# A change to a kernel

A Trainium2 kernel in raw Bass. Each change is traced through the code before it is run; then its result is given, and at the end why.

## The inputs

From the reference program:

~~~python
D_MODEL = 1024
BATCH = 1
SEQ = 256
DEPTH = 1
A_HEADS = 8
A_HEAD_DIM = 64
A_WIDTH = A_HEADS * A_HEAD_DIM
IDX_HEADS = 4
IDX_DIM = 64
TOPK_MAX = 256
B_HEADS = 8
B_NOPE_DIM = 64
B_ROPE_DIM = 32
B_QK_DIM = B_NOPE_DIM + B_ROPE_DIM
B_V_DIM = 64
B_WIDTH = B_HEADS * B_V_DIM
Q_LORA = 256
KV_LORA = 128
ROPE_THETA = 10000.0
REL_BUCKETS = 32
REL_MAX_DIST = 128
N_BRANCHES = 2
D_FF = 4 * D_MODEL
Q_BLOCK = 128
EPS = 1e-6
NEG_INF = -1e30
IN_SIZES = (A_WIDTH, A_HEAD_DIM, A_HEAD_DIM, IDX_HEADS * IDX_DIM, IDX_DIM, IDX_HEADS,
            Q_LORA, KV_LORA, B_ROPE_DIM, N_BRANCHES * D_MODEL)
D_IN = sum(IN_SIZES)
DEPTH_2 = 2
N_MIXERS = 2
N_HEADS = 16
HEAD_DIM = 64
ATTN_WIDTH = N_HEADS * HEAD_DIM
A_KV_HEADS = 2
A_WINDOW = 128
B_KV_HEADS = 2
CMP_BLOCK = 32
CMP_STRIDE = 16
CMP_HIDDEN = 256
SEL_BLOCK = 64
SEL_TOPK = 16
SEL_LOCAL = 2
B_WINDOW = 512
REL_MAX_DIST_2 = 1024
D_FF_2 = -(-(8 * D_MODEL) // (3 * 256)) * 256
BLOCK_Q = 128
SEL_QCHUNK = 64
RMS_EPS = 1e-6
def setup_inputs(seed=0):
    out = dict(first_inputs(seed))
    for name, value in second_inputs(seed + 1).items():
        if name != "x":
            out[name + "_2"] = value
    return out
def setup_inputs(seed=0):
    import zlib
    import numpy as np
    out = dict(_drawn_inputs(seed))
    spreads = {}
    factors = {'b_gate': 8.0,
     'q_latent_norm_g': 8.0,
     'kv_latent_norm_g': 8.0,
     'mlp_norm_g': 3.018,
     'attn_norm_2': 3.616,
     'a_b_qkv_2': 4.778,
     'a_sinks_2': 4.181,
     'b_cmp_pos_2': 4.162}
    for name, (base, spread) in spreads.items():
        noise = np.random.default_rng([zlib.crc32(name.encode()), seed]).standard_normal(out[name].shape)
        drawn = base * np.exp(spread * noise) if base else spread * noise
        out[name] = jnp.asarray(drawn.astype(out[name].dtype))
    for name, factor in factors.items():
        out[name] = (out[name] * factor).astype(out[name].dtype)
    return out
~~~

## The kernel

This version passes the check below. Parts that the changes do not touch are left out, as marked.

~~~python
import math
from contextlib import ExitStack
import numpy as np
import concourse.bass as bass
from concourse import mybir
from concourse.alu_op_type import AluOpType as ALU
F32 = mybir.dt.float32
F32R = mybir.dt.float32r
BF16 = mybir.dt.bfloat16
I32 = mybir.dt.int32
ACT = mybir.ActivationFunctionType
AX = mybir.AxisListType
P = 128
T = 256
NT = T // P
D = 1024
KC = D // P
HD = 64
# ... lines 19 to 29 left out
EPS = 1e-6
# ... lines 31 to 38 left out
COL = {}
_at = 0
for _n, _k in VECS:
    COL[_n] = _at
# ... lines 43 to 81 left out
    slots, tiles, stage = [], [], {}
# ... lines 83 to 87 left out
        stage[name] = (len(slots), len(tiles))
    def plain(w, layer, kc0, kc, c0, cols, cuts=None):
# ... lines 90 to 130 left out
    for layer in range(2):
# ... lines 132 to 152 left out
SLOTS, TILES, STAGE = weight_slots()
def area(work, at, *shape):
    n = int(np.prod(shape))
    ap = work[:, at:at + n]
    names = "abcd"[:len(shape)]
    if len(shape) == 1:
        return ap
    return ap.rearrange(f"p ({' '.join(names)}) -> p {' '.join(names)}",
                        **{k: v for k, v in zip(names[1:], shape[1:])})
def build_program(nc, A, out):
    ctx = ExitStack()
    with ctx:
        def sb(name, shape, dt=F32, where=ctx):
            return where.enter_context(nc.sbuf_tensor(name, shape, dt))
        def sem(name):
            return ctx.enter_context(nc.semaphore(name))
# ... lines 169 to 173 left out
        bigc = area(big, 0, KC, T)
# ... lines 175 to 178 left out
        hh = sb("hh", [P, KC, T], F32R)
        hl = sb("hl", [P, KC, T], F32R)
        ident = sb("ident_sb", [P, P])
        ones = sb("ones", [P, P])
        cols = sb("cols", [P, NVEC + 32])
# ... lines 184 to 186 left out
        var = sb("var", [P, T])
        rstd = sb("rstd", [P, T])
        rtmp = sb("rtmp", [P, T])
# ... lines 190 to 213 left out
        eps = sb("eps_col", [P, 1])
# ... lines 215 to 220 stand in the diff
        s1.close()
# ... lines 222 to 251 left out
        qs = sb("qs", [P, 16, T], F32R, where=s6)
        kh = sb("kh", [P, 2, 2, T], F32R, where=s6)
# ... lines 254 to 279 left out
        vT = area(work, 20352, 4, T)
# ... lines 281 to 294 left out
        c_tmp = area(work, 21888, 3, 4 * 2 * NC)
# ... lines 296 to 301 stand in the diff
        consts = sem("consts_loaded")
# ... lines 303 to 307 left out
        hi_done = sem("tile_hi_done")
# ... lines 309 to 314 stand in the diff
        eps_in = sem("eps_written")
        pool_ready = sem("pool_constants")
        x_done = sem("x_chunk_done")
        x_part = sem("x_chunk_with_first_half")
        q_hi = sem("query_or_key_hi_done")
# ... lines 320 to 325 stand in the diff
        norm_done = sem("normalised")
        hh_done = sem("h_hi_done")
        h_done = sem("h_pair_done")
# ... lines 329 to 331 left out
        ev_act = sem("evacuated_by_act")
# ... lines 333 to 394 left out
        UNITS = []
# ... lines 396 to 414 left out
        for g in range(2):
            for w in range(2):
                for t in range(NT):
                    u = dict(name=("slc", "win")[w], t=t, nk=P * (t + 1), scale=HD ** -0.5, branch=1 + w, g=g,
# ... lines 419 to 421 left out
                             bias=lambda h, t=t, g=g: bias2[:, 8 * g + h, P * (1 - t):T])
                    u["first"] = w == 0
                    UNITS.append(u)
        for g in range(2):
            for t in range(NT):
                UNITS.append(dict(name="cmp", t=t, nk=NC, scale=HD ** -0.5, branch=0, g=g, first=False, y=4 * g,
# ... lines 428 to 430 left out
                                  bias=lambda h, t=t, g=g: biasC[:, t, :, 8 * g + h]))
# ... lines 432 to 449 left out
        def t_out(u, k):
            C, rows = (UNITS[u]["nk"] + P - 1) // P, min(P, UNITS[u]["nk"])
# ... lines 452 to 458 stand in the diff
               "ck", "cv", "xo1", "xo3"]
        ev = {n: (ev_act, i + 1) for i, n in enumerate(EVA)} | {n: (ev_dve, i + 1) for i, n in enumerate(EVD)}
        NORM = {}
        for i, n in enumerate(["attn", "mlp", "mid", "attn2_0", "ffn2_0", "attn2_1", "ffn2_1", "final"]):
            NORM[n] = i
        PAIR = {n: i for i, n in enumerate(n for n in NORM if n != "mid")}
        SUM_OF = {"mlp": "out", "mid": "ff2", "ffn2_0": "wo0", "attn2_1": "down0", "ffn2_1": "wo1", "final": "down1"}
        SUMMED = list(SUM_OF)
        SQ_AT, _n = {}, 0
# ... lines 468 to 481 stand in the diff
            H_AT[name], ND_AT[name] = _n, _m
            _n += 8 if name in LATE else 4
            _m += 0 if name in LATE else 4
        FF_NORM = {"ff1": "mlp", "gu0": "ffn2_0", "gu1": "ffn2_1"}
        NORM_G = {"attn": COL["attn_norm_g"], "mlp": COL["mlp_norm_g"], "attn2_0": COL["attn_norm_2"],
                  "ffn2_0": COL["ffn_norm_2"], "attn2_1": COL["attn_norm_2"] + 8, "ffn2_1": COL["ffn_norm_2"] + 8}
        LAST_HALF = {"out": 0, "wo0": KC, "wo1": KC}
# ... lines 489 to 494 stand in the diff
            return 2 + i % 2
        def x_ready(pe_or, name, fc):
            pe_or.wait_ge(x_done, 8 * RES[name] + fc + 1)
        fills = [0] * 8
        filled = {}
        @block.tensor
        def _(pe):
            released = {}
            def open_bank(b, reader):
                if b in released:
                    pe.wait_ge(*released[b])
                released[b] = reader
            def close_bank(mm, name, b):
                fills[b] += 1
                filled[name] = (full[b], fills[b])
                mm.then_inc(full[b], 1)
# ... lines 511 to 540 left out
            def to_rows(name, i, r0, width, b, ready):
                pe.wait_ge(*ready)
                open_bank(b, ev[name])
                r = slice(r0, r0 + width)
                for t in range(NT):
                    mm = pe.transpose(psum[b][:, width * t:width * t + width], vT[r, i, P * t:P * t + P], ident[r, r])
                close_bank(mm, name, b)
            def tile_ready(n, more=0):
                pe.wait_ge(lo_done, n + 1 + more)
            def half(b, j=0):
                return psum[b][:, T * j:T * j + T]
# ... lines 552 to 565 left out
            def variance(name, chunks, count, wait):
                b = 2
                open_bank(b, (var_done, wait))
                for k in range(count):
                    if k % 2 == 0 or name in ("cq", "ckv"):
                        yield k
# ... lines 572 to 578 stand in the diff
                    pe.wait_ge(sq_sum, SUM_AT[name] + BY_POOL[name] + 1)
                    pe.matmul(half(2), ones[:, :], bigc[:, 0, :], start=True, stop=False)
                    for i, k in enumerate(range(BY_POOL[name], KC)):
                        pe.wait_ge(squares, SQ_AT[name] + i + 1)
# ... lines 583 to 594 left out
            feature_tile(n, half(0), hh, hl, norm="attn").then_inc(tiles_done, 1)
# ... lines 596 to 792 left out
            def stage_loop(name, body):
                tpi, passes, rest, _ = LOOP[name]
                with pe.Fori(0, passes) as i:
                    body(i, ST[name], tpi * i)
                for p in range(rest):
                    body(passes + p, ST[name] + tpi * (passes + p), 0)
# ... lines 799 to 818 left out
            def down_tiles(i, n0, more, name):
# ... lines 820 to 833 left out
            stage_loop("ff1", lambda i, n0, more: up_tiles(i, n0, more, "ff1"))
# ... lines 835 to 847 stand in the diff
                    tile_ready(m)
                    open_bank(b, (x_part, KC * layer + fc + 1))
# ... lines 850 to 861 stand in the diff
                    scores(5)
                    transposes(4, (0, 1))
                    projected(8, 0, "sq6")
# ... lines 865 to 888 left out
                    first_half(6, 2)
# ... lines 890 to 908 stand in the diff
                    transposes(8, (2, 3))
                    scores(10)
                    pe.wait_ge(*ev["vslc"])
# ... lines 912 to 919 left out
                    def compressor(i):
                        kv, j = i // 4, i % 4
# ... lines 922 to 927 left out
                        for k in range(4):
                            jp = 4 * j + k
                            at = slice(2 * NC * jp, 2 * NC * (jp + 1))
# ... lines 931 to 1033 left out
        def _(act):
            ordered = [0]
            next_hi = [0]
            def step(ins):
                ordered[0] += 1
                ins.then_inc(act_seq, 1)
            def settled():
                act.wait_ge(act_seq, ordered[0])
# ... lines 1042 to 1047 left out
            def prefetch(n):
                while next_hi[0] <= min(n, len(TILES) - 1):
                    split_high(next_hi[0])
                    next_hi[0] += 1
            def tile(n):
                prefetch(n + 3)
                act.wait_ge(tiles_done, n + 1)
            def half(b, j=0):
                return psum[b][:, T * j:T * j + T]
# ... lines 1057 to 1077 left out
            def root(i):
                name, width = VARW[i - 1]
                act.wait_ge(*filled[f"var_{name}"])
                act.activation(rstd[:, :], half(2), ACT.Ln, scale=1.0 / width, bias=eps[:, :]).then_inc(ln_done, 1)
                act.wait_ge(ln_done, i)
                act.activation(rstd[:, :], rstd[:, :], ACT.Exp, scale=-0.5).then_inc(rstd_raw, 1)
# ... lines 1084 to 1088 left out
            def norm(name, wait):
                square_x(name, wait)
                root(VARI[name])
                if name not in ("mid", "final"):
                    high(name)
# ... lines 1094 to 1101 left out
            def both_halves(dst, src, bias=None):
                for i in range(2):
                    o = dst(slice(HD * i, HD * i + HD))
                    if bias is None:
                        ins = act.activation(o, src, ACT.Copy)
                    else:
                        ins = act.activation(o, src, ACT.Identity, bias=bias)
                return ins
# ... lines 1110 to 1192 left out
            def exps(u, k):
                U = UNITS[u]
# ... lines 1195 to 1229 left out
            def take_columns(u):
                U = UNITS[u]
# ... lines 1232 to 1282 left out
            def stage_loop(name, body):
                tpi, passes, rest, _ = LOOP[name]
                prefetch(ST[name] + 2)
                looping[0] = True
                with act.Fori(0, passes) as i:
                    body(i, ST[name], 32 * i, tpi * i)
                looping[0] = False
# ... lines 1290 to 1343 stand in the diff
                    take_transposed(5, 2)
# ... lines 1345 to 1368 left out
                    prefetch(ST["wo0"] + 10)
# ... lines 1370 to 1385 stand in the diff
                        ins.then_inc(ev_act, 1)
                    def compressor_high(kv):
                        act.wait_ge(x_pos, kv + 1)
                        act.activation(xch[:, kv, :], xc_raw[:, kv, :], ACT.Copy).then_inc(cx_hi, 1)
                    def compressed_rows(kv):
                        act.wait_ge(tiles_done, ST["cmp"] + 4 * kv + 4)
                        act.activation(craw[0:2 * NC, kv, :], half(0)[0:2 * NC, :], ACT.Copy).then_inc(ev_act, 1)
# ... lines 1393 to 1408 stand in the diff
                                   scale=-1.0).then_inc(g48_e, 1)
# ... lines 1410 to 1425 stand in the diff
                    compressor_rows(n + 13, 0)
# ... lines 1427 to 1516 left out
                name = f"gu{layer}"
# ... lines 1518 to 1524 stand in the diff
                act.activation(y_out[:, b // 2, 0:512], psum[4 + b][:, :], ACT.Copy).then_inc(ev_act, 1)
        @block.vector
        def _(dve):
            ordered = [0]
            next_lo = [0]
            def step(ins):
                ordered[0] += 1
                ins.then_inc(dve_seq, 1)
            def settled():
                dve.wait_ge(dve_seq, ordered[0])
# ... lines 1535 to 1538 left out
            def prefetch(n):
                while next_lo[0] <= min(n, len(TILES) - 1):
                    split_low(next_lo[0])
                    next_lo[0] += 1
            def tile(n):
                prefetch(n + 3)
                dve.wait_ge(tiles_done, n + 1)
            def half(b, j=0):
                return psum[b][:, T * j:T * j + T]
# ... lines 1548 to 1552 left out
            for b in range(4):
                dve.wait_ge(*filled[f"xT{b}"])
                dve.tensor_copy(x[:, 2 * b:2 * b + 2, :], psum[4 + b][:, :].rearrange("p (k t) -> p k t", k=2)).then_inc(x_done, 2)
# ... lines 1556 to 1573 stand in the diff
                    dve.wait_ge(hh_done, H_AT[name] + j + 1)
                    dve.tensor_tensor(hl[:, 2 * j:2 * j + 2, :], bigc[:, 2 * j:2 * j + 2, :],
                                      hh[:, 2 * j:2 * j + 2, :].bitcast(F32), ALU.subtract).then_inc(h_done, 1)
# ... lines 1577 to 1590 left out
            def key_steps(c):
                for t in range(NT):
                    if c:
                        dve.wait_ge(*filled[f"steps{c - 1}{t}"])
                    rows = 64 * (t + 1)
# ... lines 1596 to 1785 left out
                        ins = dve.tensor_tensor_reduce(out=s_buf[u % 2][:, h, 0:nk], in0=s_out(u, k)[:, j, :], in1=U["bias"](h),
                                                       scale=-U["scale"], scalar=-LOW1 if h8 is None else nsinks[:, h8:h8 + 1],
                                                       op0=ALU.add, op1=ALU.min, accum_out=mn[:, u % 3, h:h + 1])
# ... lines 1789 to 1901 left out
            def stage_loop(name, body):
                tpi, passes, rest, _ = LOOP[name]
                prefetch(ST[name] + 2)
                looping[0] = True
                with dve.Fori(0, passes) as i:
                    body(i, ST[name], tpi * i)
                looping[0] = False
                next_lo[0] = ST[name] + tpi * passes + 3
                for p in range(rest):
                    body(passes + p, ST[name] + tpi * (passes + p), 0)
# ... lines 1912 to 1939 left out
            def ff2_tiles(i, n0, more):
                for j in range(8):
                    split_low_ahead(n0 + j, more)
                for f in range(2):
# ... lines 1944 to 1978 stand in the diff
                            ins.then_inc(ev_dve, 1)
                def keys_low(w, src, first_hi, bias=None):
                    for g in range(2):
                        dve.wait_ge(q_hi, first_hi + g)
                        r = slice(HD * g, HD * g + HD)
                        for i in range(2):
                            o = kl[HD * i:HD * i + HD, w, g, :]
                            hi = kh[r, w, g, :].bitcast(F32)
# ... lines 1987 to 1994 left out
# ... lines 1995 to 2017 stand in the diff
                    prefetch(ST["wo0"] + 3)
# ... lines 2019 to 2032 left out
                else:
# ... lines 2034 to 2039 left out
                    def compressor_low(kv):
                        dve.wait_ge(cx_hi, 3 + kv)
                        dve.tensor_tensor(xcl[:, kv, :], xc_raw[:, kv, :], xch[:, kv, :].bitcast(F32), ALU.subtract)\
                           .then_inc(cx_done, 1)
                    def values_in_rows(w, b):
# ... lines 2045 to 2081 stand in the diff
                    prefetch(n + 18)
# ... lines 2083 to 2137 left out
                square_projection(f"wo{layer}", COL["a_b_o_2"] if layer == 0 else None)
                root(f"ffn2_{layer}", D)
                prefetch(ST[f"gu{layer}"] + 2)
# ... lines 2141 to 2147 stand in the diff
                dve.tensor_copy(y_out[:, b // 2, 512 * (b % 2):512 * (b % 2) + 512], psum[4 + b][:, :]).then_inc(ev_dve, 1)
        @block.gpsimd
        def _(pool):
# ... lines 2151 to 2189 left out
            def load_bias(w):
                each = P // COPIES
                for b in range(each):
                    src = bass.AP(tensor=tables.tensor, offset=tables.offset + w * 16 * COPIES * SPAN + 2 * P - b,
# ... lines 2194 to 2203 left out
            def hidden_loop(name):
# ... lines 2205 to 2209 left out
                if name != "ff1":
# ... lines 2211 to 2217 stand in the diff
                    pool.wait_ge(sq_one, k + one_at + 1)
                    pool.tensor_tensor(bigc[:, 0:1, :], bigc[:, 0:1, :], bigc[:, 1:2, :], ALU.add).then_inc(sq_sum, 1)
                    pool.wait_ge(sq_sum, k + SUM_AT[name] + 2)
# ... lines 2221 to 2278 left out
def kernel(**inputs):
# ... lines 2280 to 2283 left out
    for name, value in [*inputs.items(), *(("c_" + k, v) for k, v in CONST.items())]:
        a = np.ascontiguousarray(value)
        arrays[name + "_in"] = a
        A[name] = nc.dram_tensor(name + "_in", a.shape, mybir.dt.from_np(a.dtype), kind="ExternalInput").ap()
# ... lines 2288 to 2291 left out
~~~

## The check

Each version is built for the chip and then run in the instruction-level simulator with its race detector on. The run must end, and the outputs must be finite and agree with the reference within bounds. A version can fail by a data race, a semaphore race, a deadlock, NaN or inf, wrong values, a read of memory that it has not written, or a refusal by the build. The simulator fills memory that was never written with NaN and refuses most reads of bytes that still belong to an earlier tile.

## Change 1, to the kernel above

~~~diff
--- before.py
+++ after.py
@@ -215,6 +215,7 @@
         iw = sb("iw", [P, NT, 4])
         max8 = sb("max8", [P, 8])
         max8_free = sb("credit_place", [P, 1])
+        gain2 = sb("mid_and_attention_gain", [P, KC])
         W = 22912
         s1 = ExitStack()
         work = sb("work", [P, W], where=s1)
@@ -296,6 +297,8 @@
         y_out = area(work, 0, NT, D)
         xc_raw = area(work, 18304, 2, 16 * 2 * NC)
         rope_tmp = area(work, 16768, 4, MH * MR // 2)
+        scaled_q = [area(work, 10240, 4, T), area(work, 19264, 4, T)]
+        mid_rstd, mid_var, mid_tmp = (area(work, 11264 + T * i, T) for i in range(3))
         psum = [ctx.enter_context(nc.psum_tensor(f"bank{i}", [P, 512], F32)) for i in range(8)]
         tables = nc.dram_tensor("bias_tables", [2, 16, COPIES, SPAN], F32, kind="Internal").ap()
         x_loaded = sem("x_loaded")
@@ -309,6 +312,8 @@
         lo_done = sem("tile_lo_done")
         tiles_done = sem("tiles_done")
         full = [sem(f"bank_full{i}") for i in range(8)]
+        gain_in = sem("mid_and_attention_gain_ready")
+        scaled = sem("projection_times_root")
         act_seq = sem("act_order")
         dve_seq = sem("dve_order")
         pool_seq = sem("pool_order")
@@ -320,6 +325,7 @@
         squares = sem("squares_done")
         sq_one = sem("chunk_squared")
         sq_sum = sem("squares_summed")
+        mid_step = sem("chunk_times_gain_and_its_square")
         ln_done = sem("variance_log_done")
         var_done = sem("variance_done")
         rstd_raw = sem("rstd_started")
@@ -452,7 +458,7 @@
             return psum[T_BANK + k % 2][0:rows, 0:2 * C * P].rearrange("p (j c q) -> p j c q", j=2, c=C)
         EVA = (["ak", "iq0", "tables0", "tables1", "biasC", "iq1", "ik", "cq0", "cq1", "ckv", "krT", "aq0", "aq1", "aq2", "aq3",
                 "uq00", "uq01", "uq10", "uq11", "qT0", "qT1", "qT2", "qT3"]
-               + ["svT", "vslcT", "g48T", "vwinT", "kcmp", "vcmp", "craw0", "craw1", "chid", "xo0", "xo2"])
+               + ["kcmp", "vcmp", "craw0", "craw1", "chid", "xo0", "xo2"])
         EVD = ["cols", "oh_up", "av", "iw", "kr", "ukv00", "ukv01", "ukv10", "ukv11", "kT0", "kT1", "kT2", "kT3",
                "sq0", "sq1", "sq2", "sq3", "sk", "sq4", "sv", "sq5", "sq6", "sq7",
                "nq0", "nq1", "nq2", "nq3", "kslc", "kwin", "vslc", "nq4", "vwin", "g48", "nq5", "nq6", "nq7",
@@ -468,14 +474,14 @@
         BY_POOL = {name: 4 if name in ("ffn2_0", "ffn2_1") else 7 for name in SUMMED}
         for name in NORM:
             SQ_AT[name] = _n
-            _n += KC - BY_POOL[name] if name in SUMMED else 4
+            _n += {"mid": 2, "attn2_0": 0}.get(name, KC - BY_POOL[name] if name in SUMMED else 4)
         SUM_AT, _n = {}, 0
         for name in SUMMED:
             SUM_AT[name] = _n
-            _n += BY_POOL[name] + 1
+            _n += (BY_POOL[name] + 1) * (2 if name == "mid" else 1)
         VARW = [(n, {"cq": 256, "ckv": 128}.get(n, D)) for n in
                 ["attn", "cq", "ckv", "mlp", "mid", "attn2_0", "ffn2_0", "attn2_1", "ffn2_1", "final"]]
-        LATE = {"mlp": "out", "ffn2_0": "wo0", "ffn2_1": "wo1"}
+        LATE = {"mlp": "out", "attn2_0": "ff2", "ffn2_0": "wo0", "attn2_1": "down0", "ffn2_1": "wo1"}
         LATE_OF = {v: k for k, v in LATE.items()}
         H_AT, ND_AT, _n, _m = {}, {}, 0, 0
         for name in PAIR:
@@ -489,6 +495,13 @@
         RES = {"out": 1, "ff2": 2, "mid": 3, "wo0": 4, "down0": 5, "wo1": 6, "down1": 7}
         CHUNK0 = {"ff1": 0, "gu0": FF1 // P, "gu1": FF1 // P + FF2 // P}
         GLU0 = {"gu0": 3, "gu1": 3 + 3 * (FF2 // P)}
+        GAIN = {"attn2_0": gain2[:, :], "attn2_1": cols[:, NORM_G["attn2_1"]:NORM_G["attn2_1"] + KC]}
+        SCALED = ["sq0", "sq1", "sq2", "sq3", "sk", "sv", "sq4", "sq5", "sq6", "sq7",
+                  "nq0", "nq1", "nq2", "nq3", "kslc", "vslcT", "g48T", "kwin", "vwinT",
+                  "nq4", "nq5", "nq6", "nq7", "kcmp", "vcmp"]
+        sc = {name: (scaled, i + 1) for i, name in enumerate(SCALED)}
+        def scaled_at(name):
+            return scaled_q[SCALED.index(name) >= 10][:, SCALED.index(name) % 4, :]
         LOOP = {"ff1": (8, 3, 1, 1024), "ff2": (8, 3, 1, 256), "gu0": (8, 5, 0, 512), "gu1": (8, 5, 0, 512),
                 "down0": (4, 3, 1, 256), "down1": (4, 3, 1, 256)}
         def norm_var_bank(i):
@@ -572,7 +585,15 @@
                     mm = pe.matmul(half(b), ones[:, :], chunks[:, k, :], start=(k == 0), stop=(k == count - 1))
                 close_bank(mm, f"var_{name}", b)
             VAR = ["attn", "cq", "ckv", "mlp", "mid", "attn2_0", "ffn2_0", "attn2_1", "ffn2_1", "final"]
-            BUSY = {"attn": 12, "mlp": 0, "mid": 12, "attn2_0": 16, "ffn2_0": 0, "attn2_1": 20, "ffn2_1": 0, "final": 16}
+            BUSY = {"attn": 12, "mlp": 0, "ffn2_0": 0, "attn2_1": 0, "ffn2_1": 0, "final": 16}
+            def two_sums():
+                open_bank(2, (var_done, VAR.index("attn2_0") + 1))
+                for i, (acc, last) in enumerate(((0, 7), (2, 6))):
+                    pe.wait_ge(squares, SQ_AT["mid"] + i + 1)
+                    pe.matmul(half(2, i), ones[:, :], bigc[:, last, :], start=True, stop=False)
+                    pe.wait_ge(sq_sum, SUM_AT["mid"] + 2 * BY_POOL["mid"] + 1 + i)
+                    mm = pe.matmul(half(2, i), ones[:, :], bigc[:, acc, :], start=False, stop=True)
+                close_bank(mm, "var_mid", 2)
             def main_variance(name):
                 if name in SUMMED:
                     open_bank(2, (var_done, VAR.index(name) + 1))
@@ -835,13 +856,11 @@
             stage_loop("ff2", ff2_tiles)
             for b in range(2):
                 released[b] = (x_done, 8 * RES["ff2"] + 7 + b)
-            main_variance("mid")
             for layer in range(2):
-                main_variance(f"attn2_{layer}")
                 n = ST["qkv"] if layer == 0 else ST["nsa"]
                 def projected(j, b, name):
                     tile_ready(n + j)
-                    open_bank(b, ev[name])
+                    open_bank(b, sc[name])
                     feature_tile(n + j, half(b)[0:TILES[n + j][4], :], hh, hl, norm=f"attn2_{layer}" if j == 0 else None).then_inc(tiles_done, 1)
                 def first_half(fc, b):
                     m = ST[f"wo{layer}"] + fc
@@ -850,12 +869,14 @@
                     feature_tile(m, half(b), yh, yl, ready=(lambda k: (y_done, 6 + 4 * layer)) if fc == 0 else None)\
                         .then_inc(tiles_done, 1)
                 if layer == 0:
-                    for j in range(4):
-                        projected(j, j % 2, f"sq{j}")
+                    projected(0, 0, "sq0")
+                    two_sums()
+                    for j in range(1, 4):
+                        projected(j, (1, 3, 4)[j - 1], f"sq{j}")
                     projected(4, 0, "sk")
-                    projected(5, 1, "svT")
+                    projected(5, 1, "sv")
                     projected(6, 0, "sq4")
-                    to_rows("sv", 0, 0, P, 1, ev["svT"])
+                    to_rows("sv", 0, 0, P, 1, sc["sv"])
                     pe.wait_ge(*ev["sk"])
                     scores(4)
                     projected(7, 0, "sq5")
@@ -890,19 +911,21 @@
                     rows_to_columns(7)
                     first_half(7, 3)
                 else:
-                    for j in range(4):
-                        projected(j, j % 2, f"nq{j}")
+                    projected(0, 0, "nq0")
+                    main_variance("attn2_1")
+                    for j in range(1, 4):
+                        projected(j, (1, 3, 4)[j - 1], f"nq{j}")
                     projected(4, 6, "kslc")
                     projected(5, 7, "vslcT")
                     projected(6, 0, "g48T")
                     projected(7, 1, "kwin")
                     projected(8, 0, "vwinT")
-                    to_rows("vslc", 0, 0, P, 6, ev["vslcT"])
+                    to_rows("vslc", 0, 0, P, 6, sc["vslcT"])
                     pe.wait_ge(*ev["kslc"])
                     scores(8)
                     projected(9, 0, "nq4")
-                    to_rows("g48", 2, 0, 48, 1, ev["g48T"])
-                    to_rows("vwin", 1, 0, P, 6, ev["vwinT"])
+                    to_rows("g48", 2, 0, 48, 1, sc["g48T"])
+                    to_rows("vwin", 1, 0, P, 6, sc["vwinT"])
                     scores(9)
                     transposes(8, (0, 1))
                     projected(10, 0, "nq5")
@@ -1290,54 +1313,81 @@
                 next_hi[0] = ST[name] + tpi * passes + 3
                 for p in range(rest):
                     body(passes + p, ST[name] + tpi * (passes + p), 0, 0)
-            def only_splits(tpi):
+            def splits(stage):
+                late = {s: n for n, s in LATE.items() if n in GAIN}.get(stage)
                 def body(i, n0, turn, more):
-                    for j in range(tpi):
+                    for j in range(LOOP[stage][0]):
                         split_high_ahead(n0 + j, turn, more)
+                    if late is None:
+                        return
+                    for f in range(2):
+                        fc = bass.ds(2 * i + f, 1)
+                        act.wait_ge(x_done, 8 * RES[stage] + 2 * i + f + 1)
+                        act.activation(hh[:, fc, :], x[:, fc, :], ACT.Copy, scale=GAIN[late][:, fc]).then_inc(hh_done, 1)
                 return body
             stage_loop("ff1", lambda i, n0, turn, more: up_tiles(i, n0, turn, more, "ff1"))
-            stage_loop("ff2", only_splits(8))
-            norm("mid", 8 * RES["ff2"])
+            act.wait_ge(gain_in, 1)
+            act.preload_act_table_set("natural_log_exp_and_others")
+            stage_loop("ff2", splits("ff2"))
             for layer in range(2):
-                norm(f"attn2_{layer}", 8 * RES[("mid", "down0")[layer]])
                 n = ST[("qkv", "nsa")[layer]]
-                def query_high(m, j, b):
-                    tile(m)
+                if layer == 0:
+                    g = COL["final_norm_g"] + 7
+                    act.activation(bigc[:, 7, :], x[:, 7, :], ACT.Square).then_inc(squares, 1)
+                    act.activation(bigc[:, 6, :], x[:, 7, :], ACT.Square, scale=cols[:, g:g + 1]).then_inc(squares, 1)
+                    prefetch(n + 3)
+                    i = VARI["mid"]
+                    act.wait_ge(*filled["var_mid"])
+                    act.activation(mid_rstd, half(2), ACT.Ln, scale=1.0 / D, bias=eps[:, :]).then_inc(ln_done, 1)
+                    act.wait_ge(ln_done, i)
+                    act.activation(mid_rstd, mid_rstd, ACT.Exp, scale=-0.5).then_inc(rstd_raw, 1)
+                    act.wait_ge(var_done, i)
+                    act.activation(rstd[:, :], var[:, :], ACT.Ln).then_inc(ln_done, 1)
+                    act.wait_ge(ln_done, i + 1)
+                    act.activation(rstd[:, :], rstd[:, :], ACT.Exp, scale=-0.5).then_inc(rstd_raw, 1)
+                else:
+                    act.activation(bigc[:, 7, :], x[:, 7, :], ACT.Square).then_inc(squares, 1)
+                    prefetch(n + 3)
+                    root(VARI["attn2_1"])
+                def query_high(m, j):
+                    name = f"{'sn'[layer]}q{j}"
+                    prefetch(m + 3)
+                    act.wait_ge(*sc[name])
                     for e in range(2):
                         r = slice(HD * e, HD * e + HD)
                         if layer == 0:
                             bias = cols[r, COL["a_b_qkv_2"] + j:COL["a_b_qkv_2"] + j + 1]
-                            act.activation(qs[r, 2 * j + e, :], half(b)[r, :], ACT.Identity, bias=bias).then_inc(q_hi, 1)
+                            act.activation(qs[r, 2 * j + e, :], scaled_at(name)[r, :], ACT.Identity, bias=bias).then_inc(q_hi, 1)
                         else:
-                            act.activation(qs[r, 2 * j + e, :], half(b)[r, :], ACT.Copy).then_inc(q_hi, 1)
+                            act.activation(qs[r, 2 * j + e, :], scaled_at(name)[r, :], ACT.Copy).then_inc(q_hi, 1)
                 if layer == 0:
                     for j in range(4):
-                        query_high(n + j, j, j % 2)
-                    tile(n + 4)
+                        query_high(n + j, j)
+                    prefetch(n + 7)
+                    act.wait_ge(*sc["sk"])
                     for g in range(2):
                         r = slice(HD * g, HD * g + HD)
-                        both_halves(lambda o: kh[o, 0, g, :], psum[0][r, 0:T],
+                        both_halves(lambda o: kh[o, 0, g, :], scaled_at("sk")[r, :],
                                     cols[r, COL["a_b_qkv_2"] + 8:COL["a_b_qkv_2"] + 9]).then_inc(q_hi, 1)
-                    tile(n + 5)
-                    act.activation(vT[:, 0, :], psum[1][:, 0:T], ACT.Copy).then_inc(ev_act, 1)
-                    query_high(n + 6, 4, 0)
+                    prefetch(n + 8)
+                    query_high(n + 6, 4)
                     exps(4, 0)
                     exps(4, 1)
-                    query_high(n + 7, 5, 0)
+                    query_high(n + 7, 5)
                     exps(4, 2)
                     exps(4, 3)
                     sink_exp(4)
                     take_transposed(4, 0)
                     take_transposed(4, 1)
                     exps(5, 0)
-                    query_high(n + 8, 6, 0)
+                    query_high(n + 8, 6)
                     take_transposed(4, 2)
                     take_transposed(4, 3)
                     exps(5, 1)
                     exps(5, 2)
                     exps(5, 3)
                     sink_exp(5)
-                    query_high(n + 9, 7, 0)
+                    query_high(n + 9, 7)
                     take_transposed(5, 0)
                     take_transposed(5, 1)
                     exps(6, 0)
@@ -1370,16 +1420,20 @@
                     take_columns(7)
                 else:
                     for j in range(4):
-                        query_high(n + j, j, j % 2)
-                    def keys_high(m, w, b):
-                        tile(m)
+                        query_high(n + j, j)
+                    def keys_high(m, w):
+                        name = ("kslc", "kwin")[w]
+                        prefetch(m + 3)
+                        act.wait_ge(*sc[name])
                         for g in range(2):
-                            both_halves(lambda o: kh[o, w, g, :], psum[b][HD * g:HD * g + HD, 0:T]).then_inc(q_hi, 1)
+                            both_halves(lambda o: kh[o, w, g, :], scaled_at(name)[HD * g:HD * g + HD, :]).then_inc(q_hi, 1)
                     def compressor_rows(m, kv):
-                        tile(m)
+                        name = ("kcmp", "vcmp")[kv]
+                        prefetch(m + 3)
+                        act.wait_ge(*sc[name])
                         for g in range(2):
                             for a in range(2):
-                                src = psum[0][HD * g:HD * g + HD, a:a + 1]
+                                src = scaled_at(name)[HD * g:HD * g + HD, a:a + 1]
                                 src = bass.AP(tensor=src.tensor, offset=src.offset, ap=[src.ap[0], [2, 16], [16, NC]])
                                 dst = xc_raw[HD * a:HD * a + HD, kv, :].rearrange("p (j g c) -> p j g c", j=16, g=2)
                                 ins = act.activation(dst[:, :, g, :], src, ACT.Copy)
@@ -1393,16 +1447,12 @@
                     def exps_behind(u, *groups):
                         for k in groups:
                             exps(u, k)
-                    keys_high(n + 4, 0, 6)
-                    tile(n + 5)
-                    act.activation(vT[:, 0, :], psum[7][:, 0:T], ACT.Copy).then_inc(ev_act, 1)
-                    tile(n + 6)
-                    act.activation(vT[0:48, 2, :], psum[0][0:48, 0:T], ACT.Copy).then_inc(ev_act, 1)
-                    keys_high(n + 7, 1, 1)
-                    tile(n + 8)
-                    act.activation(vT[:, 1, :], psum[0][:, 0:T], ACT.Copy).then_inc(ev_act, 1)
+                    keys_high(n + 4, 0)
+                    prefetch(n + 9)
+                    keys_high(n + 7, 1)
+                    prefetch(n + 11)
                     exps_behind(8, 0, 1)
-                    query_high(n + 9, 4, 0)
+                    query_high(n + 9, 4)
                     exps_behind(8, 2, 3)
                     act.wait_ge(*filled["g48"])
                     act.activation(gate48[:, :, :], psum[1][:, 0:96].rearrange("p (t n) -> p t n", t=NT), ACT.Exp,
@@ -1410,16 +1460,16 @@
                     take_transposed(8, 0)
                     take_transposed(8, 1)
                     exps_behind(9, 0)
-                    query_high(n + 10, 5, 0)
+                    query_high(n + 10, 5)
                     take_transposed(8, 2)
                     take_transposed(8, 3)
                     exps_behind(9, 1, 2)
-                    query_high(n + 11, 6, 0)
+                    query_high(n + 11, 6)
                     exps_behind(9, 3)
                     take_transposed(9, 0)
                     take_transposed(9, 1)
                     exps_behind(10, 0)
-                    query_high(n + 12, 7, 0)
+                    query_high(n + 12, 7)
                     take_transposed(9, 2)
                     take_transposed(9, 3)
                     exps_behind(10, 1, 2, 3)
@@ -1518,7 +1568,9 @@
                 act.preload_act_table_set("sigmoid_and_others")
                 stage_loop(name, lambda i, n0, turn, more: up_tiles(i, n0, turn, more, name))
                 up_tiles(5, ST[name] + 40, 0, 0, name, 4)
-                stage_loop(f"down{layer}", only_splits(4))
+                if layer == 0:
+                    act.preload_act_table_set("natural_log_exp_and_others")
+                stage_loop(f"down{layer}", splits(f"down{layer}"))
             norm("final", 8 * RES["down1"])
             for b in (0, 2):
                 act.wait_ge(*filled[f"xo{b}"])
@@ -1556,18 +1608,20 @@
             dve.wait_ge(*filled["cols"])
             dve.tensor_copy(cols[:, :], psum[0][:, 0:NVEC + 32]).then_inc(ev_dve, 1)
             dve.wait_ge(*ev["cols"])
+            dve.tensor_tensor(gain2[:, :], cols[:, COL["final_norm_g"]:COL["final_norm_g"] + KC],
+                              cols[:, NORM_G["attn2_0"]:NORM_G["attn2_0"] + KC], ALU.mult).then_inc(gain_in, 1)
             VARN = {n: i + 1 for i, n in enumerate(["attn", "cq", "ckv", "mlp", "mid", "attn2_0", "ffn2_0", "attn2_1", "ffn2_1", "final"])}
             def root(name, width):
                 dve.wait_ge(ln_done, VARN[name])
                 dve.tensor_scalar(var[:, :], half(2), 1.0 / width, EPS, ALU.mult, ALU.add).then_inc(var_done, 1)
                 dve.wait_ge(rstd_raw, VARN[name])
-                step(dve.tensor_tensor(rtmp[:, :], rstd[:, :], rstd[:, :], ALU.mult))
+                refine(rstd[:, :], var[:, :], rtmp[:, :])
+            def refine(r, v, t):
+                step(dve.tensor_tensor(t, r, r, ALU.mult))
                 settled()
-                step(dve.scalar_tensor_tensor(out=rtmp[:, :], in0=rtmp[:, :], scalar=-0.5, in1=var[:, :],
-                                              op0=ALU.mult, op1=ALU.mult))
+                step(dve.scalar_tensor_tensor(out=t, in0=t, scalar=-0.5, in1=v, op0=ALU.mult, op1=ALU.mult))
                 settled()
-                step(dve.scalar_tensor_tensor(out=rstd[:, :], in0=rtmp[:, :], scalar=1.5, in1=rstd[:, :],
-                                              op0=ALU.add, op1=ALU.mult))
+                step(dve.scalar_tensor_tensor(out=r, in0=t, scalar=1.5, in1=r, op0=ALU.add, op1=ALU.mult))
                 settled()
             def norm(name, g0=None):
                 def low(j):
@@ -1944,35 +1998,60 @@
                     dve.wait_ge(tiles_done, n0 + 7 + f + more)
                     xf = x[:, bass.ds(2 * i + f, 1), :]
                     dve.tensor_tensor(xf, half(f).unsqueeze(1), xf, ALU.add).then_inc(x_done, 1)
-            def down_tiles(i, n0, more):
+                    low_of_sum("attn2_0", 2 * i + f)
+            def low_of_sum(name, fc):
+                at = bass.ds(fc, 1)
+                dve.wait_ge(hh_done, H_AT[name] + fc + 1)
+                dve.wait_ge(x_done, 8 * RES[LATE[name]] + fc + 1)
+                dve.scalar_tensor_tensor(out=hl[:, at, :], in0=x[:, at, :], scalar=GAIN[name][:, at],
+                                         in1=hh[:, at, :].bitcast(F32), op0=ALU.mult, op1=ALU.subtract).then_inc(h_done, 1)
+            def down_tiles(i, n0, more, layer):
                 for f in range(2):
                     split_low_ahead(n0 + 2 * f, more)
                     split_low_ahead(n0 + 2 * f + 1, more)
                     dve.wait_ge(tiles_done, n0 + 2 * f + 2 + more)
                     xf = x[:, bass.ds(2 * i + f, 1), :]
                     dve.tensor_tensor(xf, half(f).unsqueeze(1), xf, ALU.add).then_inc(x_done, 1)
+                    if layer == 0:
+                        low_of_sum("attn2_1", 2 * i + f)
             stage_loop("ff1", lambda i, n0, more: up_tiles(i, n0, more, "ff1"))
             stage_loop("ff2", ff2_tiles)
-            root("mid", D)
-            for k in range(KC):
-                dve.scalar_tensor_tensor(out=x[:, k, :], in0=x[:, k, :],
-                                         scalar=cols[:, COL["final_norm_g"] + k:COL["final_norm_g"] + k + 1],
-                                         in1=rstd[:, :], op0=ALU.mult, op1=ALU.mult).then_inc(x_done, 1)
             for layer in range(2):
-                norm(f"attn2_{layer}")
                 n = ST[("qkv", "nsa")[layer]]
-                def query_low(m, j, bank, his):
-                    tile(m)
+                prefetch(n + 3)
+                if layer == 0:
+                    i = VARN["mid"]
+                    dve.wait_ge(*filled["var_mid"])
+                    step(dve.tensor_scalar(rtmp[:, :], half(2), EPS / D, EPS * EPS, ALU.mult, ALU.add))
+                    settled()
+                    dve.scalar_tensor_tensor(out=var[:, :], in0=half(2, 1), scalar=1.0 / D, in1=rtmp[:, :],
+                                             op0=ALU.mult, op1=ALU.add).then_inc(var_done, 1)
+                    dve.wait_ge(ln_done, i)
+                    dve.tensor_scalar(mid_var, half(2), 1.0 / D, EPS, ALU.mult, ALU.add).then_inc(var_done, 1)
+                    prefetch(n + 4)
+                    dve.wait_ge(rstd_raw, i + 1)
+                    refine(rstd[:, :], var[:, :], rtmp[:, :])
+                else:
+                    root("attn2_1", D)
+                def scale(name, m, bank, to=None):
+                    rows = TILES[m][4]
+                    prefetch(m + 3)
+                    dve.wait_ge(tiles_done, m + 1)
+                    dst = scaled_at(name) if to is None else vT[0:rows, to, :]
+                    dve.tensor_tensor(dst, half(bank)[0:rows, :], rstd[0:rows, :], ALU.mult).then_inc(scaled, 1)
+                def query_low(j, his):
+                    src = scaled_at(f"{'sn'[layer]}q{j}")
+                    dve.wait_ge(*sc[f"{'sn'[layer]}q{j}"])
                     for e in range(2):
                         a, b = slice(HD * e, HD * e + HD), slice(HD * (1 - e), HD * (1 - e) + HD)
                         dve.wait_ge(q_hi, his + e + 1)
                         hi = qs[a, 2 * j + e, :].bitcast(F32)
                         if layer == 0:
                             bias = cols[a, COL["a_b_qkv_2"] + j:COL["a_b_qkv_2"] + j + 1]
-                            ins = dve.scalar_tensor_tensor(out=qs[b, 2 * j + e, :], in0=half(bank)[a, :], scalar=bias,
+                            ins = dve.scalar_tensor_tensor(out=qs[b, 2 * j + e, :], in0=src[a, :], scalar=bias,
                                                            in1=hi, op0=ALU.add, op1=ALU.subtract)
                         else:
-                            ins = dve.tensor_tensor(qs[b, 2 * j + e, :], half(bank)[a, :], hi, ALU.subtract)
+                            ins = dve.tensor_tensor(qs[b, 2 * j + e, :], src[a, :], hi, ALU.subtract)
                         if e == 0:
                             step(ins)
                         else:
@@ -1995,23 +2074,46 @@
                 def add_half(fc, b):
                     prefetch(ST[f"wo{layer}"] + fc + 4)
                     dve.wait_ge(tiles_done, ST[f"wo{layer}"] + fc + 1)
-                    dve.tensor_tensor(x[:, fc, :], half(b), x[:, fc, :], ALU.add).then_inc(x_part, 1)
+                    if layer == 0:
+                        g = COL["final_norm_g"] + fc
+                        dve.wait_ge(x_done, 8 * RES["mid"] + 8)
+                        dve.scalar_tensor_tensor(out=x[:, fc, :], in0=x[:, fc, :], scalar=cols[:, g:g + 1], in1=half(b),
+                                                 op0=ALU.mult, op1=ALU.add).then_inc(x_part, 1)
+                    else:
+                        dve.tensor_tensor(x[:, fc, :], half(b), x[:, fc, :], ALU.add).then_inc(x_part, 1)
                 if layer == 0:
-                    for j in range(4):
-                        query_low(n + j, j, j % 2, 2 * j)
-                    tile(n + 4)
-                    keys_low(0, psum[0], 9, cols[:, COL["a_b_qkv_2"] + 8:COL["a_b_qkv_2"] + 9])
-                    query_low(n + 6, 4, 0, 10)
+                    def residual_times_root(a):
+                        o = x[:, 4 * a:4 * a + 4, :]
+                        dve.tensor_tensor(o, o, mid_rstd.unsqueeze(1).broadcast_to([P, 4, T]), ALU.mult).then_inc(x_done, 4)
+                    scale("sq0", n, 0)
+                    scale("sq1", n + 1, 1)
+                    query_low(0, 0)
+                    scale("sq2", n + 2, 3)
+                    query_low(1, 2)
+                    scale("sq3", n + 3, 4)
+                    query_low(2, 4)
+                    scale("sk", n + 4, 0)
+                    query_low(3, 6)
+                    scale("sv", n + 5, 1, 0)
+                    keys_low(0, scaled_at("sk"), 9, cols[:, COL["a_b_qkv_2"] + 8:COL["a_b_qkv_2"] + 9])
+                    refine(mid_rstd, mid_var, mid_tmp)
+                    scale("sq4", n + 6, 0)
                     dve.wait_ge(*filled["sv"])
                     dve.tensor_tensor(v2[:, 0, :, :], psum[1][:, 0:T].rearrange("p (t d) -> p t d", t=NT),
                                       bv_row[:, :].unsqueeze(1).broadcast_to([P, NT, P]), ALU.add).then_inc(ev_dve, 1)
+                    query_low(4, 10)
                     dve.wait_ge(bias2_in, 16 * P // COPIES)
                     soften(4)
-                    query_low(n + 7, 5, 0, 12)
+                    scale("sq5", n + 7, 0)
                     soften(5)
-                    query_low(n + 8, 6, 0, 14)
+                    query_low(5, 12)
+                    scale("sq6", n + 8, 0)
+                    residual_times_root(0)
+                    query_low(6, 14)
                     finish(4)
-                    query_low(n + 9, 7, 0, 16)
+                    scale("sq7", n + 9, 0)
+                    residual_times_root(1)
+                    query_low(7, 16)
                     soften(6)
                     y_low(4)
                     finish(5)
@@ -2045,37 +2147,50 @@
                         name = ("vslc", "vwin")[w]
                         dve.wait_ge(*filled[name])
                         dve.tensor_copy(v2[:, w, :, :], psum[b][:, 0:T].rearrange("p (t d) -> p t d", t=NT)).then_inc(ev_dve, 1)
-                    for j in range(4):
-                        query_low(n + j, j, j % 2, 18 + 2 * j)
-                    tile(n + 4)
-                    keys_low(0, psum[6], 18 + 9)
-                    tile(n + 7)
-                    keys_low(1, psum[1], 18 + 11)
+                    scale("nq0", n, 0)
+                    scale("nq1", n + 1, 1)
+                    query_low(0, 18)
+                    scale("nq2", n + 2, 3)
+                    query_low(1, 20)
+                    scale("nq3", n + 3, 4)
+                    query_low(2, 22)
+                    scale("kslc", n + 4, 6)
+                    query_low(3, 24)
+                    scale("vslcT", n + 5, 7, 0)
+                    keys_low(0, scaled_at("kslc"), 18 + 9)
+                    scale("g48T", n + 6, 0, 2)
+                    scale("kwin", n + 7, 1)
                     prefetch(n + 11)
+                    scale("vwinT", n + 8, 0, 1)
+                    keys_low(1, scaled_at("kwin"), 18 + 11)
                     values_in_rows(0, 6)
                     dve.wait_ge(bias2_in, 32 * P // COPIES)
                     soften(8)
-                    query_low(n + 9, 4, 0, 18 + 12)
+                    scale("nq4", n + 9, 0)
                     values_in_rows(1, 6)
+                    query_low(4, 18 + 12)
                     soften(9)
                     dve.wait_ge(g48_e, 1)
                     step(dve.tensor_scalar(gate48[:, :, :], gate48[:, :, :], 1.0, None, ALU.add))
                     settled()
                     dve.reciprocal(gate48[:, :, :], gate48[:, :, :]).then_inc(ev_dve, 1)
                     dve.wait_ge(*ev["g48"])
-                    query_low(n + 10, 5, 0, 18 + 14)
+                    scale("nq5", n + 10, 0)
                     soften(10)
+                    query_low(5, 18 + 14)
                     finish(8)
-                    query_low(n + 11, 6, 0, 18 + 16)
-                    query_low(n + 12, 7, 0, 18 + 18)
+                    scale("nq6", n + 11, 0)
+                    scale("nq7", n + 12, 0)
+                    query_low(6, 18 + 16)
                     soften(11)
+                    query_low(7, 18 + 18)
                     finish(9)
-                    prefetch(n + 16)
+                    scale("kcmp", n + 13, 0)
                     soften(12)
                     compressor_positions(0)
                     finish(10)
                     compressor_low(0)
-                    prefetch(n + 17)
+                    scale("vcmp", n + 14, 0)
                     soften(13)
                     compressor_positions(1)
                     finish(11)
@@ -2141,7 +2256,7 @@
                 name = f"gu{layer}"
                 stage_loop(name, lambda i, n0, more: up_tiles(i, n0, more, name))
                 up_tiles(5, ST[name] + 40, 0, name, 4)
-                stage_loop(f"down{layer}", down_tiles)
+                stage_loop(f"down{layer}", lambda i, n0, more: down_tiles(i, n0, more, layer))
             norm("final", COL["final_norm_2"])
             for b in (1, 3):
                 dve.wait_ge(*filled[f"xo{b}"])
@@ -2211,7 +2326,29 @@
                     hidden_low(passes, name, 2)
             def sum_squares(name):
                 m, stage, count = SUMMED.index(name), SUM_OF[name], BY_POOL[name]
-                base, one_at = 8 * RES[stage], SUM_AT[name] - m
+                base, one_at = 8 * RES[stage], sum(BY_POOL[before] for before in SUMMED[:m])
+                def two_sums(k):
+                    g = COL["final_norm_g"] + k
+                    at = SUM_AT[name] + 2 * (k + 1)
+                    pool.wait_ge(x_done, k + base + 1)
+                    pool.tensor_tensor(bigc[:, 1:2, :], x[:, k:k + 1, :], x[:, k:k + 1, :], ALU.mult).then_inc(sq_one, 1)
+                    pool.tensor_scalar(bigc[:, 3, :], x[:, k, :], cols[:, g:g + 1], None, ALU.mult).then_inc(mid_step, 1)
+                    pool.wait_ge(sq_one, k + one_at + 1)
+                    pool.tensor_tensor(bigc[:, 0:1, :], bigc[:, 0:1, :], bigc[:, 1:2, :], ALU.add).then_inc(sq_sum, 1)
+                    pool.wait_ge(mid_step, 2 * k + 1)
+                    pool.tensor_tensor(bigc[:, 4, :], bigc[:, 3, :], bigc[:, 3, :], ALU.mult).then_inc(mid_step, 1)
+                    pool.wait_ge(mid_step, 2 * k + 2)
+                    pool.wait_ge(sq_sum, at + 1)
+                    pool.tensor_tensor(bigc[:, 2, :], bigc[:, 2, :], bigc[:, 4, :], ALU.add).then_inc(sq_sum, 1)
+                    pool.wait_ge(sq_sum, at + 2)
+                if name == "mid":
+                    pool.wait_ge(x_done, base + 1)
+                    pool.memset(bigc[:, 0, :], 0.0).then_inc(sq_sum, 1)
+                    pool.memset(bigc[:, 2, :], 0.0).then_inc(sq_sum, 1)
+                    pool.wait_ge(sq_sum, SUM_AT[name] + 2)
+                    for k in range(count):
+                        two_sums(k)
+                    return
                 def chunk(k, index):
                     pool.wait_ge(x_done, k + base + 1)
                     pool.tensor_tensor(bigc[:, 1:2, :], x[:, index, :], x[:, index, :], ALU.mult).then_inc(sq_one, 1)
~~~

### Trace

1. Hunks in order.
- New SBUF `gain2` [P, 8]; work areas `scaled_q` 10240–11264 and 19264–20288, and `mid_rstd`, `mid_var`, `mid_tmp` 11264–12032.
- New semaphores `gain_in`, `scaled`, `mid_step`.
- Transposed names leave `EVA`; `SQ_AT`, `SUM_AT` and `LATE` are recounted; `GAIN`, `SCALED` and `sc` are added.
- PE: `two_sums` into bank 2, both halves; projections into banks 0, 1, 3, 4 released by `sc`.
- ACT: late high halves in the ff2 and down0 loops; mid roots; queries and keys read from `scaled_q`.
- DVE: `gain2`, `refine`, `low_of_sum`, the mid variance, `scale`, `residual_times_root`.
- Pool: `two_sums` in bigc 0–4.

2. Spaces. NC = (256-32)/16+1 = 15, so `xc_raw` is 18304 + 2·16·30 = 19264, and the second `scaled_q` begins there. It ends at 20288, below `vT` at 20352. The occupants near 10240–12032 are in omitted lines. `gain2` adds 32 bytes per partition.

3. Gains. DVE writes `gain2` after `ev["cols"]` and increments `gain_in`; ACT has `act.wait_ge(gain_in, 1)` before the ff2 loop. DVE's own read in `low_of_sum` follows `hh_done`, which follows ACT's wait. Closed.

4. Late high and low halves. In ff2, i = 0, f = 0 waits for x_done 17; the last trip i = 3, f = 1 waits for 24. ACT then writes hh chunk fc, and DVE waits for `H_AT + fc + 1`. Eight increments match the eight that `LATE` gives `H_AT`. ff2's x_done follows PE's ff2 tiles, after ff1's reads of hh. Closed.

5. Pool sums. The memsets give 2. Each k adds one to each accumulator; k = 6 has at = SUM_AT+14, then 15 for bigc 0 and 16 for bigc 2. PE waits for `SUM_AT + 14 + 1 + i`, thus 15 and 16. `mid_step` waits are 2k+1 and 2k+2, and `sq_one` is offset 7 for mid. The Trainium skill says consecutive Pool instructions are no barrier between cores; each dependent pair has a wait here. The reserved 16 matches `(7 + 1) * 2`.

6. Algebra. bigc 7 holds x² and bigc 6 (g·x)². The variance is S2/D + EPS·S1/D + EPS², which is the product of the squares of the two normalisations' denominators. x is later multiplied by `mid_rstd` and by g in `add_half`, after x_done 32 = 8·3 + 8. Both `residual_times_root` calls give 4+4. Values agree.

7. PE accumulation in bank 2. Half 0 takes start then stop before half 1's start clears the bank's bits. Half 0's group is finished, so clearing loses no sum. `open_bank(2, (var_done, 6))` releases the bank only after both counted DVE increments, 5 and 6.

8. Rotation of `scaled_q`. sq0..3 take slots 0..3, sk slot 0, sq4 slot 2, sq5 slot 3, sq6 slot 0, sq7 slot 1. `scale("sk")` follows `query_low(0, 0)`, which waited for q_hi 2; sq4 follows `query_low(2, 4)`, and sq6 follows `keys_low` at q_hi 10. In layer 1 nq0 begins at slot 2, kslc is slot 2 after `query_low(0, 18)`, kwin slot 1 after `query_low(3, 24)`, vcmp slot 0 after `query_low(5, …)`. Scale order matches `SCALED`, including sk, sv, sq4. Closed.

9. Is `EVD` still in order? It lists "sk", "sq4", "sv", but DVE now increments for sv before query 4; likewise vwin before nq4. Waiting for `ev["sv"]` becomes later, which is safe. A wait for `ev["sq4"]` would be early, but the printed one has become `sc`. Units 4 and 5 use the first KV head's queries by their order, so nothing printed fails.

10. Bank 2 readers at the mid variance. ACT:
`act.wait_ge(*filled["var_mid"])`
`act.activation(mid_rstd, half(2), ACT.Ln, …).then_inc(ln_done, 1)`.
DVE:
`dve.wait_ge(*filled["var_mid"])`
`step(dve.tensor_scalar(rtmp[:, :], half(2), …))`, `settled()`, then `in0=half(2, 1)` with `var_done`.
Only after these comes `dve.wait_ge(ln_done, i)`, before the third read.

11. Is the Ln ordered against DVE's first two reads? ACT has no DVE wait between `filled` and the Ln; its `act.wait_ge(var_done, i)`, i = 5, follows the Ln. DVE's `ln_done` wait comes after its two reads. Both engines are therefore released by the same PE increment and read the same bank on all four quadrants. The second DVE read uses the other half, which is the same bank.

12. Does two reads matter? The Trainium skill's PSUM page says ScalarE and VectorE reads of one bank and quadrant at once raise `PSUM_COLLISION`, reads against reads included, whether columns overlap or not. The ordinary `root` orders exactly this: its `dve.wait_ge(ln_done, VARN[name])` stands before its read of `half(2)`. The mid block moves that order behind two reads. No printed line restores it.

13. Root chain otherwise. `ln_done` 5 then 6, `rstd_raw` 5 then 6, `var_done` 5 then 6 have one incrementing engine each. `mid_var` is read in `refine` after later settled DVE operations. No cycle appears: PE's two_sums waits on Pool and ACT squares, both waiting only on ff2's x_done.

14. Removed `tile(...)` waits in ACT are replaced by `sc` waits, which follow DVE's `tiles_done` waits, so PE completion is still implied.

15. Weighing. Counts, slots and algebra hold, and the relabelled `EVD` is harmless in printed lines. The unordered ACT and DVE reads of bank 2 are the fault met first, at the start of layer 0. The forecast is a PSUM bank conflict reported as a race. The remaining doubt is whether the detector counts a pair of reads.

Verdict before the run: it fails with a data race (chance of passing: 32 in 100).

### Result

The version failed with a data race.

~~~text
PsumBankConflict: PSUM bank conflict (core 0): Activation READ(bank2) and the earlier DVE READ(bank2) both use PSUM bank 2, partitions 0-31, and nothing orders them: the earlier instruction is DVE instruction #485 and engine Activation is only synchronized with DVE instructions through #483.
Prior Instruction I-9566 : DVE TensorScalarPtr wait:S[bank_full2]>=13 out=[dt.float32@rtmp_set:[[256, 128], [1, 256]]] in=[dt.float32@bank2_set:[[512, 128], [1, 256]], 0.0000000009765625, 0.000000000001] op0=AluOpType.mult reverse0=False op1=AluOpType.add reverse1=False apply_transpose=False is_tensor_scalar_addr=False is_scalar_tensor_tensor=False is_tensor_tensor_scan=False negate_second_output=False  update:S[dve_order]++1
Current Instruction I-7514 : ACT Activation wait:S[bank_full2]>=13 out=[dt.float32@work_set+11264:[[22912, 128], [1, 256]]] in=[dt.float32@bank2_set:[[512, 128], [1, 256]], dt.float32@eps_col_set:[[1, 128], [1, 1]], 0.0009765625, 0] func=ActivationFunctionType.Ln  update:S[variance_log_done]++1
~~~

## Trying a fix

Steps 10 to 12 found it: DVE's `rtmp` read and ACT's `work_set+11264` Ln both wait only for bank_full2 at 13. The Ln must follow var_done 5. Likely also, DVE's `prefetch(n + 4)` needs a high half that ACT splits only after `sc["sq0"]`; ACT must split earlier.

~~~diff
--- before.py
+++ after.py
@@ -1339,11 +1339,12 @@
                     i = VARI["mid"]
                     act.wait_ge(*filled["var_mid"])
+                    act.wait_ge(var_done, i)
                     act.activation(mid_rstd, half(2), ACT.Ln, scale=1.0 / D, bias=eps[:, :]).then_inc(ln_done, 1)
                     act.wait_ge(ln_done, i)
                     act.activation(mid_rstd, mid_rstd, ACT.Exp, scale=-0.5).then_inc(rstd_raw, 1)
-                    act.wait_ge(var_done, i)
                     act.activation(rstd[:, :], var[:, :], ACT.Ln).then_inc(ln_done, 1)
                     act.wait_ge(ln_done, i + 1)
                     act.activation(rstd[:, :], rstd[:, :], ACT.Exp, scale=-0.5).then_inc(rstd_raw, 1)
+                    prefetch(n + 4)
                 else:
                     act.activation(bigc[:, 7, :], x[:, 7, :], ACT.Square).then_inc(squares, 1)
~~~

DVE's settled first read and its second read, which raises var_done to 5, now precede the Ln; ln_done 5 precedes DVE's third read. Neither DVE read needs ACT's Ln, so the moved wait closes no cycle. The early split of tile n + 4 can at most need tile n, which PE issues before `two_sums`. Counts stay as they were. The work areas at 10240 to 12032 and the reordered `EVD` names, whose other users are left out, remain the main risk. Chance of passing: 66 in 100.

The patched version failed with a data race.

~~~text
RaceCondition: Single-core race (core 0)
WRITE(work) without proper synchronization with prior op READ(work) which is DVE instruction #848, but this WRITE is only synchronized with DVE instructions through #847.
Prior Instruction I-10187 : DVE TensorTensor wait:S[query_or_key_hi_done]>=25 out=[dt.float32r@qs_set+263680:[[4096, 64], [1, 256]]] in=[dt.float32@work_set+19520:[[22912, 64], [1, 256]], dt.float32@qs_set+1536:[[4096, 64], [1, 256]]] op=AluOpType.subtract  update:S[dve_order]++1
Current Instruction I-10207 : DVE TensorTensor wait:S[tiles_done]>=206 out=[dt.float32@work_set+19520:[[22912, 128], [1, 256]]] in=[dt.float32@bank1_set:[[512, 128], [1, 256]], dt.float32@rstd_set:[[256, 128], [1, 256]]] op=AluOpType.mult  update:S[projection_times_root]++1
~~~

### A second try, on top of the first

The first fault is gone; one that it hid now shows. DVE reads `work_set+19520`, slot 1 of the second `scaled_q`, in `query_low(3, 24)` with e = 0: q_hi 25, `qs` offset 1536 for j = 3. The later write there is `scale("kwin", n + 7, 1)`, since nq3 is index 13 and kwin index 17, both 1 modulo 4. After that query DVE waits in `keys_low(0, …)` for ACT, which waited for kslc, scaled before `query_low(3, 24)`. So step 8's closure by q_hi 24 covers ACT's reads only, and DVE stays ordered through #847, not #848. The change's call order set this off. DVE must wait for both halves of query 3: `settled()` for e = 0 and `ev["nq3"]` for e = 1. At the other printed reuses in layer 1 a later scaled tile or a settled step, likely in `finish` for vcmp, has been waited for in between.

~~~diff
--- before.py
+++ after.py
@@ -2158,4 +2158,6 @@
                     scale("kslc", n + 4, 6)
                     query_low(3, 24)
+                    settled()
+                    dve.wait_ge(*ev["nq3"])
                     scale("vslcT", n + 5, 7, 0)
                     keys_low(0, scaled_at("kslc"), 18 + 9)
~~~

Both waits count increments that DVE has already issued, so they cannot block, and they stand before the next `ev_dve` increment, kslc, so no uncounted increment precedes them. They order both reads of slot 1 before kwin's write. No count or space changes. `ev["nq3"]` lies before the reordered vwin and nq4 in `EVD`. Later layer 1 users of vwin, nq4 and the compressor slots have not yet run, and lines left out may hide another fault there. Chance of passing: 70 in 100.

The patched version passed the check.

The runs confirm that both reported races are gone; the patched version was not run on a chip. The moved wait and the two waits after query 3 cure them. No run tested `prefetch(n + 4)` or `settled()` alone. The first try's "can at most need tile n" is a guess at the left-out `split_high`. The second try's "q_hi 24" is wrong: `query_low(3, 24)` waits for q_hi 25 and 26.

## Why change 1 failed

The rule that decides the first race is on the Trainium skill's PSUM page: two engines may not use one bank and quadrant at once, reads against reads included. In the passing kernel ACT called `norm("mid", 8 * RES["ff2"])` and DVE called `root("mid", D)`, which waits for `ln_done` before it touches `half(2)`.

A chip would be harmed if those reads overlap: that page measured ScalarE-read against VectorE-read as raising `PSUM_COLLISION`, mostly with wrong data. This kernel was not run on one.

The rule behind the second race is that the check does not take issue order on DVE for completion: a write over bytes that DVE read earlier needs a wait or an explicit drain that covers the read. Before the change these lines needed none, because `query_low` read its query from `half(bank)` in PSUM and no slot of `scaled_q` was rewritten. No run shows that a chip would meet this second race.

The trace in hindsight. The forecast was right, and steps 10 to 12 decided it.

Step 8 is false where it lists "kwin slot 1 after `query_low(3, 24)`" among the reuses and ends "Closed": being issued after that query, and the query's own wait for ACT, do not order the write after DVE's reads. The second run reported exactly this reuse. The patched version's pass bears out the other reuses as far as the check goes.

Step 15's "relabelled `EVD`" is not in the change, which leaves that list as it was; what moved is DVE's increment order, `sv` before `sq4` and `vwin` before `nq4`. The same holds for "reordered" in the two tries.

Step 9's "Units 4 and 5 use the first KV head's queries by their order" is a guess resting on left-out lines, and step 2 leaves the occupants near 10240 to such lines. No step followed DVE's `prefetch(n + 4)` against ACT's place in the splits. Step 13's "No cycle appears" is therefore likely false: DVE reaches that prefetch before `scale("sq0")`, and ACT splits tile n + 4 only after `sc["sq0"]`. That DVE's split waits for ACT's high half rests on the left-out `split_low`, and no run showed the deadlock.

The first result settles step 15's doubt: the detector counts a pair of reads.

To carry over. When a change adds or moves PSUM accesses, check that semaphores order every access by one engine to a bank and quadrant against the other engines' accesses to it, reads against reads and different halves included. When it also rotates SBUF slots, check for each rewrite that the writing engine has waited for its own earlier reads, directly or through another engine that waited for a later compute instruction of it, or has an explicit drain behind them, and not only for the other engine's reads.
